# A change to a kernel

A Trainium2 kernel in raw Bass. Each change is traced through the code before it is run; then its result is given, and at the end why.

## The inputs

From the reference program:

~~~python
D_MODEL = 2048
BATCH = 1
SEQ = 512
DEPTH = 1
PLE_DIM = 256
D_FF = 4 * D_MODEL
MIX_WIDTH = D_MODEL
HG_WIDTH = MIX_WIDTH // 2
HG_HEAD_DIM = 128
HG_HEADS = HG_WIDTH // HG_HEAD_DIM
GLA_WIDTH = MIX_WIDTH - HG_WIDTH
GLA_HEADS = 4
GLA_DV = GLA_WIDTH // GLA_HEADS
GLA_DK = GLA_DV // 2
GLA_KEY_WIDTH = GLA_HEADS * GLA_DK
GLA_GATE_RANK = 16
GLA_GATE_NORM = 16.0
CONV_WIDTH = 4
CHUNK = 64
EPS = 1e-6
SPLIT_POINTS = (
    HG_WIDTH,
    2 * HG_WIDTH,
    3 * HG_WIDTH,
    4 * HG_WIDTH,
    4 * HG_WIDTH + GLA_KEY_WIDTH,
    4 * HG_WIDTH + 2 * GLA_KEY_WIDTH,
    4 * HG_WIDTH + 2 * GLA_KEY_WIDTH + GLA_WIDTH,
    4 * HG_WIDTH + 2 * GLA_KEY_WIDTH + 2 * GLA_WIDTH,
)
IN_WIDTH = 4 * HG_WIDTH + 2 * GLA_KEY_WIDTH + 2 * GLA_WIDTH + GLA_GATE_RANK
CONV_CH = 2 * GLA_KEY_WIDTH + GLA_WIDTH
kernel_name = "hgrn2_gla_parallel_hybrid"
_drawn_inputs = setup_inputs
def setup_inputs(seed: int = 0) -> dict:
    key = jax.random.key(seed)
    ks = jax.random.split(key, 24)
    f32 = jnp.float32
    def nrm(k, shape, scale):
        return jax.random.normal(k, shape, f32) * scale
    def gain(k, shape):
        return 1.0 + 0.02 * jax.random.normal(k, shape, f32)
    return {
        "x": nrm(ks[0], (BATCH, SEQ, D_MODEL), 1.0),
        "p": nrm(ks[1], (DEPTH, BATCH, SEQ, PLE_DIM), 1.0),
        "g_mix": gain(ks[2], (DEPTH, D_MODEL)),
        "w_in": nrm(ks[3], (DEPTH, D_MODEL, IN_WIDTH), D_MODEL ** -0.5),
        "lb_logits": nrm(ks[4], (DEPTH, HG_WIDTH), 1.0),
        "g_hg_norm": gain(ks[5], (DEPTH, HG_WIDTH)),
        "conv_w": nrm(ks[6], (DEPTH, CONV_WIDTH, CONV_CH), CONV_WIDTH ** -0.5),
        "w_gla_gate": nrm(ks[7], (DEPTH, GLA_GATE_RANK, GLA_KEY_WIDTH), GLA_GATE_RANK ** -0.5),
        "b_gla_gate": nrm(ks[8], (DEPTH, GLA_KEY_WIDTH), 0.1),
        "g_gla_norm": gain(ks[9], (DEPTH, GLA_WIDTH)),
        "w_out": nrm(ks[10], (DEPTH, MIX_WIDTH, D_MODEL), MIX_WIDTH ** -0.5),
        "g_mlp": gain(ks[11], (DEPTH, D_MODEL)),
        "w_up": nrm(ks[12], (DEPTH, D_MODEL, D_FF), D_MODEL ** -0.5),
        "w_down": nrm(ks[13], (DEPTH, D_FF, D_MODEL), D_FF ** -0.5),
        "g_ple": gain(ks[14], (DEPTH, D_MODEL)),
        "w_pg": nrm(ks[15], (DEPTH, D_MODEL, D_MODEL), D_MODEL ** -0.5),
        "w_pp": nrm(ks[16], (DEPTH, PLE_DIM, D_MODEL), PLE_DIM ** -0.5),
        "g_final": gain(ks[17], (D_MODEL,)),
    }
def setup_inputs(seed=0):
    import zlib
    import numpy as np
    out = dict(_drawn_inputs(seed))
    spreads = {}
    factors = {'g_mix': 2.698,
     'g_hg_norm': 88.39,
     'w_gla_gate': 4.88,
     'b_gla_gate': 41.476,
     'g_gla_norm': 93.001,
     'g_mlp': 11.916,
     'g_ple': 200.0,
     'g_final': 22.337,
     'p': 8.0,
     'w_pg': 8.0,
     'w_pp': 8.0}
    for name, (base, spread) in spreads.items():
        noise = np.random.default_rng([zlib.crc32(name.encode()), seed]).standard_normal(out[name].shape)
        drawn = base * np.exp(spread * noise) if base else spread * noise
        out[name] = __import__('jax').numpy.asarray(drawn.astype(out[name].dtype))
    for name, factor in factors.items():
        out[name] = (out[name] * factor).astype(out[name].dtype)
    return out
~~~

## The kernel

This version passes the check below. Parts that the changes do not touch are left out, as marked.

~~~python
import math
from contextlib import ExitStack
import concourse.bass as bass
from concourse import mybir
F32 = mybir.dt.float32
F32R = mybir.dt.float32r
BF16 = mybir.dt.bfloat16
U8 = mybir.dt.uint8
ALU = mybir.AluOpType
ACT = mybir.ActivationFunctionType
ds = bass.ds
P = 128
S = 512
NT = S // P
D = 2048
KT = D // P
HG_HEADS, GLA_HEADS = 8, 4
# ... lines 18 to 23 left out
FF = 4 * D
# ... lines 25 to 27 left out
CONV = 4
LEVELS = 7
# ... lines 30 to 39 left out
HG_UNITS, GLA_UNITS = 4, 6
U_HG = 0
U_CODE = U_HG + HG_UNITS * HG_HEADS
U_GLA = U_CODE + 1
U_OUT = U_GLA + GLA_UNITS * GLA_HEADS
U_MLP = U_OUT + KT
CH = 8
CHUNKS = FF // P // CH
# ... lines 48 to 53 left out
R_PP = R_MLP + CHUNKS * MLP_RESULTS
R_PG = R_PP + KT
V_CONV, V_MIX, V_MLP, V_PLE, V_FINAL = 0, 64, 80, 96, 112
# ... lines 57 to 63 stand in the diff
        self.gla = kind == "gla"
# ... lines 65 to 79 left out
class Unit:
    def __init__(self, first, per=0, i=0):
        self.first, self.per, self.i = first, per, i
        self.u = first + per * i
        self.slot = first % 2
        self.turn = first // 2 + per // 2 * i
    def next(self):
        return Unit(self.first + 1, self.per, self.i)
def build(nc, x, p, g_mix, w_in, lb_logits, g_hg_norm, conv_w, w_gla_gate, b_gla_gate, g_gla_norm,
# ... lines 89 to 98 left out
    xT_dram = nc.dram_tensor("xT_scratch", (KT, P, S), F32, kind="Internal").ap()
    ctx = ExitStack()
    with ctx:
        def sb(name, shape, dt=F32, stack=None):
            return (stack or ctx).enter_context(nc.sbuf_tensor(name, shape, dt))
        def sem(name):
            return ctx.enter_context(nc.semaphore(name))
        def tile(t, i):
            return t[:, ds(i, 1), :].rearrange("q o s -> q (o s)")
        u_hi = sb("u_hi", [P, KT, S], F32R)
        u_lo = sb("u_lo", [P, KT, S], F32R)
# ... lines 110 to 112 left out
        ident = sb("ident", [P, P])
        ones = sb("ones", [P, P])
        vec1 = sb("vec1", [P, P])
# ... lines 116 to 118 left out
        lb = sb("lb", [P, HG_HEADS])
        minus_one_plus_lb = sb("minus_one_plus_lb", [P, HG_HEADS])
# ... lines 121 to 126 stand in the diff
        y = sb("y", [P, KT, S], stack=reg1)
# ... lines 128 to 130 left out
        x_in = y[:, :, :].rearrange("q (t c) s -> q t (c s)", t=NT)
# ... lines 132 to 135 left out
        zv = mx("zv", [P, 2, S])
        kk = mx("kk", [P, S])
        b = mx("b", [P, S])
        tmp = mx("tmp", [P, 3, S])
        kl = mx("kl", [P, 4, S])
        ql = mx("ql", [P, 4, 256])
        conv_in = mx("conv_in", [P, CONV - 1 + S])
# ... lines 143 to 145 left out
        zg = mx("zg", [P, 2, S])
        ez = mx("ez", [P, S])
        norm = mx("norm", [P, 3, S])
        A = mx("A", [P, NT * S])
# ... lines 150 to 159 stand in the diff
        a_lo = sb("a_lo", [P, CH, S], F32R)
        h = sb("h", [P, KT, S])
        p_hi = sb("p_hi", [P, 2, S], F32R)
        p_lo = sb("p_lo", [P, 2, S], F32R)
        relu = sb("relu", [P, 2, S])
        p_in = relu[:, :, :].rearrange("q a (c d) -> q (a c) d", d=PLE)
        work = sb("work", [P, 2, S])
        norm2 = sb("norm2", [P, 3, S])
        pp = nc.alloc_sbuf_tensor_at("pp", [P, KT, S], F32, offset=region1)
        sum_sq = sb("sum_sq", [P, S])
        sq_tmp = sb("sq_tmp", [P, S])
        tok = sb("tok", [P, 3, NT])
        bank = [ctx.enter_context(nc.psum_tensor(f"bank{i}", [P, S], F32)) for i in range(8)]
        rows_landed, gate_landed, p_landed = sem("rows_landed"), sem("gate_landed"), sem("p_landed")
        x_landed = [sem(f"x_landed{c}") for c in range(NT)]
        xT_stored = [sem(f"xT_stored{c}") for c in range(4)]
        h_landed = [sem(f"h_landed{c}") for c in range(KT // 4)]
        out_stored = sem("out_stored")
        raw_landed = [sem("raw_landed0"), sem("raw_landed1")]
        pool_step, vec_ps, vec_ready, lb_step, lb_exp = (
            sem("pool_step"), sem("vec_ps"), sem("vec_ready"), sem("lb_step"), sem("lb_exp"))
        w_hi_ready, w_lo_ready = sem("w_hi_ready"), sem("w_lo_ready")
        z_done, z_evac = sem("z_done"), sem("z_evac")
# ... lines 183 to 188 stand in the diff
        sig_step, sig_act = sem("sig_step"), sem("sig_act")
        gate_zeroed, alpha_w, alpha_ps, conv_step = (
            sem("gate_zeroed"), sem("alpha_w"), sem("alpha_ps"), sem("conv_step"))
        diff_ready, exp_ready, level_ready = sem("diff_ready"), sem("exp_ready"), sem("level_ready")
        diag_done, scores_done, cross_done, vT_done = (
            sem("diag_done"), sem("scores_done"), sem("cross_done"), sem("vT_done"))
# ... lines 195 to 203 left out
        pg_step, pg_act, hg_ready, turned, outT_placed = (
            sem("pg_step"), sem("pg_act"), sem("hg_ready"), sem("turned"), sem("outT_placed"))
# ... lines 206 to 218 left out
        def row(v, i):
            return v[:, i * P:(i + 1) * P]
# ... lines 221 to 234 stand in the diff
                    sp.compute_val(at * 4)
                if not isinstance(unit.u, int) or unit.u >= 2:
                    sp.wait_ge(w_lo_ready, unit.u - 1)
# ... lines 238 to 242 left out
            def load_square(first, w, i, j):
# ... lines 244 to 254 stand in the diff
            load_hg(first, 3)
            with sp.Fori(1, HG_HEADS) as i:
# ... lines 257 to 263 left out
                    load(hd.unit(j), w_in_k[:, :, ds(col, P)], KT, col)
# ... lines 265 to 273 stand in the diff
            with sp.Fori(2, KT // 2) as i:
# ... lines 275 to 283 left out
            for j in range(2):
                load(Unit(U_PP + j), w_pp_k[:, :, j * D // 2:(j + 1) * D // 2], 2)
# ... lines 286 to 292 stand in the diff
                    sp.wait_ge(tok_scaled, t + 1)
                sp.dma_start(out_tok[:, t, :].rearrange("q (m f) -> q m f", m=KT),
                             h[:, :, t * P:(t + 1) * P]).then_inc(out_stored, 16)
            sp.wait_ge(out_stored, 16 * NT)
        @block.gpsimd
        def _(pool):
            pool.memset(ident[:], 0.0).then_inc(pool_step, 1)
            pool.wait_ge(pool_step, 1)
            pool.affine_select(out=ident[:], in_=ident[:], compare_op=ALU.not_equal, fill=1.0, base=0,
# ... lines 302 to 315 stand in the diff
                n = P // (half if diagonal else 2 * half)
                width = S if diagonal else 256
                m = mask_f[:, 0:width]
                pool.wait_ge(pool_step, step)
                pool.memset(m, 1.0).then_inc(pool_step, 1)
# ... lines 321 to 328 left out
                pool.affine_select(out=m, in_=m, compare_op=ALU.is_ge, fill=0.0, base=0,
                                   pattern=[[0, NT], [-2 * half, n], [0, half]], channel_multiplier=1)\
                    .then_inc(pool_step, 1)
                pool.wait_ge(pool_step, step + 2)
                pool.affine_select(out=m, in_=m, compare_op=ALU.is_ge, fill=0.0, base=half - 1,
                                   pattern=[[0, NT], [2 * half, n], [0, half]], channel_multiplier=-1)\
                    .then_inc(pool_step, 1)
# ... lines 336 to 351 stand in the diff
                pool.tensor_copy(w_gate_h[:], w_gate[:, ds(hd.h * P, P)]).then_inc(alpha_w, 1)
# ... lines 353 to 380 left out
            square_sum(Head("gla", GLA_HEADS - 1))
# ... lines 382 to 402 stand in the diff
                    act.wait_ge(z_done, done)
                act.wait_ge(raw_landed[unit.slot], 16 * unit.turn + 16)
                act.activation(w_hi[:, unit.slot, :], w_raw[:, unit.slot, :], ACT.Copy).then_inc(w_hi_ready, 1)
            def rms_ln_exp(buf, step, count, done, n):
                act.wait_ge(step, count)
                act.activation(buf[1], buf[0], ACT.Ln).then_inc(done, 1)
                act.wait_ge(done, n + 1)
                act.activation(buf[1], buf[1], ACT.Exp, scale=-0.5).then_inc(done, 1)
# ... lines 411 to 434 left out
            def silu(hd, what, j=0):
                n = hd.sigmoid(what, j)
                act.wait_ge(sig_step, SIG_V * n + 1)
                inverse_1_plus_exp(n, -1.0)
# ... lines 439 to 478 left out
            def iteration(hd, prev):
# ... lines 480 to 487 left out
                if prev:
                    square_o(prev)
                if hd.gla:
# ... lines 491 to 498 stand in the diff
                    head_norm(prev)
# ... lines 500 to 502 left out
                level_exps(hd, range(EARLY + 1))
# ... lines 504 to 524 stand in the diff
                iteration(Head("hg", i), Head("hg", i - 1))
            split_hi(Unit(U_CODE + 1), U_CODE)
# ... lines 527 to 529 left out
            last = Head("gla", GLA_HEADS - 1)
            def split_y(tiles):
                for k in tiles:
                    act.activation(u_hi[:, k, :], y[:, k, :], ACT.Copy).then_inc(u_hi_ready, 1)
            act.wait_ge(y_ready, HEADS - 1)
# ... lines 535 to 541 stand in the diff
            square_o(last)
            head_norm(last)
            act.wait_ge(y_ready, HEADS)
            act.wait_ge(z_done, U_OUT)
# ... lines 546 to 554 left out
            for k in range(KT):
# ... lines 556 to 561 left out
                split_h(k, V_MLP)
# ... lines 563 to 572 stand in the diff
                    act.activation(work[:, j % 2, :], relu[:, j % 2, :], ACT.Square)
                    act.activation(a_hi[:, j, :], relu[:, j % 2, :], ACT.Square).then_inc(a_hi_ready, 1)
                for j in range(CH):
                    split_hi(Unit(U_MLP + CH + j + 1, MLP_UNITS, c), R_MLP + MLP_RESULTS * c + CH + 2 * j)
                    if final and j:
# ... lines 578 to 595 stand in the diff
                    split_hi(unit.next(), R_PG + m)
                act.wait_ge(pg_step, 5 * m + 1)
# ... lines 598 to 605 left out
            with act.Fori(0, KT // 2 - 1) as i:
                for j in range(1, 3):
                    gate_slot(Unit(U_PG + j, 2, i), 2 * i + j)
# ... lines 609 to 614 stand in the diff
            t = NT - 1
# ... lines 616 to 618 left out
        def _(v):
# ... lines 620 to 626 left out
            def mean_square(buf, ps, n, step):
                v.tensor_scalar(buf[0], ps, 1.0 / n, EPS, ALU.mult, ALU.add).then_inc(step, 1)
            def refine(buf, out_, step, n, done, count):
                v.wait_ge(done, count)
                v.tensor_tensor(buf[2], buf[1], buf[1], ALU.mult).then_inc(step, 1)
                v.wait_ge(step, n + 1)
                v.tensor_tensor(buf[2], buf[2], buf[0], ALU.mult).then_inc(step, 1)
                v.wait_ge(step, n + 2)
                v.tensor_scalar(buf[2], buf[2], -0.5, 1.5, ALU.mult, ALU.add).then_inc(step, 1)
                v.wait_ge(step, n + 3)
                v.tensor_tensor(out_, buf[1], buf[2], ALU.mult).then_inc(step, 1)
            norm_bufs = [norm[:, i, :] for i in range(3)]
            norm2_bufs = [norm2[:, i, :] for i in range(3)]
            def stream_mean(n, bufs):
# ... lines 641 to 647 stand in the diff
                    .then_inc(sig_step, 1)
                v.wait_ge(sig_step, SIG_V * n + 2)
                v.scalar_tensor_tensor(out=inverse, in0=ez[:], scalar=2.0, in1=inverse, op0=ALU.subtract,
                                       op1=ALU.mult).then_inc(sig_step, 1)
# ... lines 652 to 656 left out
            def apply_silu(hd, what, j, z, scale=1.0):
                refine_inverse(hd.sigmoid(what, j))
                v.scalar_tensor_tensor(out=z, in0=z, scalar=-scale, in1=inverse, op0=ALU.mult, op1=ALU.mult)\
                    .then_inc(sig_step, 1)
# ... lines 661 to 688 left out
            def conv(hd, i, dst, ct):
                n = (4 * hd.h + i) * 4
                tap = lambda j: vec1[:, ds(ct + V_CONV + 16 * j, 1)]
                v.wait_ge(z_evac, hd.unit((0, 1, 2, 3)[i]).u + 1)
                v.tensor_scalar(dst, conv_in[:, CONV - 1:CONV - 1 + S], tap(CONV - 1), None, ALU.mult)\
                    .then_inc(conv_step, 1)
                for j in range(CONV - 1):
                    v.wait_ge(conv_step, n + j + 1)
                    v.scalar_tensor_tensor(out=dst, in0=conv_in[:, j:j + S], scalar=tap(j), in1=dst,
                                           op0=ALU.mult, op1=ALU.add).then_inc(conv_step, 1)
                v.wait_ge(conv_step, n + CONV)
                clamp(hd, "conv", i, dst)
# ... lines 701 to 777 left out
            def iteration(hd, prev):
# ... lines 779 to 781 left out
                if prev:
# ... lines 783 to 791 stand in the diff
                    alpha_in(hd)
# ... lines 793 to 806 left out
                if hd.gla:
# ... lines 808 to 819 stand in the diff
                    apply_silu(hd, "conv", 2, zv[:, 0, :])
                    evacuate(hd.unit(3), conv_in[:, CONV - 1:])
# ... lines 822 to 836 stand in the diff
            v.wait_ge(vec_ps, 1)
            v.tensor_copy(vec1[:], bank[1][:, 0:P])
            v.tensor_copy(vec2[:], bank[1][:, P:P + N_VEC2]).then_inc(vec_ready, 1)
# ... lines 840 to 854 stand in the diff
# ... lines 855 to 859 left out
                if k == 4:
# ... lines 861 to 863 left out
                    v.tensor_tensor(lb_e[:], lb_e[:], lb_r[:], ALU.mult).then_inc(lb_step, 1)
# ... lines 865 to 867 left out
# ... lines 868 to 876 stand in the diff
# ... lines 877 to 881 left out
            def split_y(tiles):
                for k in tiles:
                    v.wait_ge(u_hi_ready, KT + k + 1)
# ... lines 885 to 893 stand in the diff
            head_mean(last)
            head_output(last)
            split_y(range(KT - 2, KT))
# ... lines 897 to 908 stand in the diff
# ... lines 909 to 922 left out
            for f in range(2):
# ... lines 924 to 940 stand in the diff
                    if j >= 2:
                        v.wait_ge(a_hi_ready, CH * c + j - 1)
                    v.scalar_tensor_tensor(out=relu[:, j % 2, :], in0=bank[unit.slot][:, :], scalar=0.0,
                                           in1=rs_u[:], op0=ALU.max, op1=ALU.mult).then_inc(z_evac, 1)
                for j in range(CH):
# ... lines 946 to 949 left out
                    if final and j:
                        split_h(2 * j - 2, V_PLE, 3)
                        split_h(2 * j - 1, V_PLE, 3)
# ... lines 953 to 961 stand in the diff
                if m < 2:
# ... lines 963 to 975 stand in the diff
# ... lines 976 to 978 left out
                v.tensor_tensor(e, bank[(R_PG + unit.first - U_PG) % 2][:, :], rs_u[:], ALU.mult).then_inc(z_evac, 1)
# ... lines 980 to 1011 left out
        def _(pe):
# ... lines 1013 to 1019 left out
            def product(unit, r, bk, between=(), rows=range(KT), read=None):
                pe.wait_ge(w_lo_ready, unit.u + 1)
                if not isinstance(r, int) or r >= 2:
                    pe.wait_ge(z_evac, r - 1)
                for k in rows:
                    if k in between:
                        between[k]()
                    last = tri(bank[bk][:, :], *wtiles(unit, k), u_hi[:, k, :], u_lo[:, k, :], k == 0, k == KT - 1)
                    if read is not None and k < KT - 1:
                        last.then_inc(read, 1)
                if rows[-1] == KT - 1:
                    last.then_inc(z_done, 1)
# ... lines 1032 to 1048 left out
            def late_scores(hd):
# ... lines 1050 to 1056 left out
                pe.matmul(bank[6][:, 3 * P:4 * P], row(kd, 2), row(qd, 3), start=True, stop=True)
# ... lines 1058 to 1063 stand in the diff
                    pe.wait_ge(z_evac, hd.unit(2).u + 1)
                for v in range(hd.vt):
                    for t in range(NT):
                        last = pe.transpose(bank[2 + v][:, t * P:(t + 1) * P], zv[:, v, t * P:(t + 1) * P], ident[:, :])
                last.then_inc(vT_done, 1)
            def outputs(hd):
                pe.wait_ge(level_placed, LEVELS * (hd.H + 1))
                pe.wait_ge(cross_placed, hd.H + 1)
                pe.wait_ge(v_placed, hd.H + 1)
                for v in range(hd.vt):
                    for t in range(NT):
                        last = pe.matmul(bank[2 + 2 * v][:, t * P:S], V[:, t, v * P:(v + 1) * P],
                                         A[:, t * S:3 * P * t + S], start=(t == 0), stop=(t == NT - 1))
                last.then_inc(o_done, 1)
            def square_sums(hd):
                if hd.gla:
                    pe.wait_ge(osq_ready, hd.h + 1)
                else:
                    pe.wait_ge(osq_ready_hg, hd.h + 1)
                pe.matmul(bank[3][:, :], ones[:, :], norm[:, 0, :], start=True, stop=True).then_inc(norm_ps, 1)
            def alpha(hd):
                pe.wait_ge(alpha_w, hd.h + 1)
                pe.wait_ge(z_evac, U_CODE + 1)
# ... lines 1087 to 1098 stand in the diff
                    alpha(hd)
# ... lines 1100 to 1111 left out
            def x_tile(k):
                pe.wait_ge(x_landed[k // 4], 16)
                if k >= 6:
                    pe.wait_ge(xT_copied, k - 5)
                for t in range(NT):
                    last = pe.transpose(bank[2 + k % 6][:, t * P:(t + 1) * P], x_in[:, t, k * P:(k + 1) * P],
                                        ident[:, :])
# ... lines 1119 to 1129 stand in the diff
            with pe.Fori(1, HG_HEADS) as i:
                iteration(Head("hg", i), Head("hg", i - 1))
            product(Unit(U_CODE), U_CODE, U_CODE % 2)
            iteration(Head("gla", 0), Head("hg", HG_HEADS - 1))
# ... lines 1134 to 1145 stand in the diff
                for j in range(2):
# ... lines 1147 to 1149 left out
            for f in range(2):
                for t in range(NT):
                    last_t = pe.transpose(bank[3 + f][:, t * P:(t + 1) * P], p_in[:, t, f * P:(f + 1) * P], ident[:, :])
            last_t.then_inc(turned, 1)
            def mlp_chunk(c, first=False):
# ... lines 1155 to 1158 left out
                        def run():
                            if k == 10:
                                stream_sum(1)
                            pe.wait_ge(u_lo_ready, 2 * KT + k + 1)
# ... lines 1163 to 1192 left out
            def output_tile(slot, m_plus_1):
# ... lines 1194 to 1196 left out
                for t in range(NT):
                    last_t = pe.transpose(bank[3 + slot][:, t * P:(t + 1) * P], work[:, 1, t * P:(t + 1) * P],
# ... lines 1199 to 1203 left out
            with pe.Fori(1, KT // 2) as i:
                for j in range(2):
                    unit = Unit(U_PG + j, 2, i)
                    r = R_PG + j
# ... lines 1208 to 1217 stand in the diff
def kernel(**inputs):
# ... lines 1219 to 1231 left out
~~~

## The check

Each version is built for the chip and then run in the instruction-level simulator with its race detector on. The run must end, and the outputs must be finite and agree with the reference within bounds. A version can fail by a data race, a semaphore race, a deadlock, NaN or inf, wrong values, a read of memory that it has not written, or a refusal by the build. The simulator fills memory that was never written with NaN and refuses most reads of bytes that still belong to an earlier tile. The race detector takes semaphore waits and drains, with what follows from them, as order. Queue order serves between TensorE's matmuls and transposes, except in the row-tile case below; on another engine it does not order a compute instruction's write after an earlier compute instruction's read, whatever the distance. It also counts as data races, when nothing orders them, two engines on one PSUM bank and 32-partition quadrant, reads included; two matmuls from different row tiles of one tiling mode into one bank and quadrant; and two Pool instructions in which different Q7 cores both read or both write the same 16 partitions, the cores being counted from each operand's start partition. A wait on an engine's compute instruction covers its earlier compute instructions. Most reads of SBUF or PSUM bytes last written under another tensor's name are refused, padding included.

## Change 1, to the kernel above

~~~diff
--- before.py
+++ after.py
@@ -57,7 +57,7 @@
 W_HG, W_GLA, W_LB, W_BG = 0, 8, 16, 24
 N_VEC2 = 28
 SIG_V, SIG_A = 4, 3
-POOL_STEPS = 10 + 4 * LEVELS + 3
+POOL_STEPS = 9 + 4 * LEVELS + 3 + 2
 LEVEL_AT = [(3, 0), (3, 256), (4, 0), (4, 256), (5, 0), (5, 256), (6, 0)]
 class Head:
     def __init__(self, kind, h):
@@ -121,6 +121,8 @@
         one_col = sb("one_col", [P, 1])
         ln_scale_col = sb("ln_scale_col", [P, 1])
         ln_shift_col = sb("ln_shift_col", [P, 1])
+        x_sum = sb("x_sum", [P, NT * NT])
+        x_rs = sb("x_rs", [P, 3, NT])
         rs_u = sb("rs_u", [P, S])
         reg1, reg2 = ExitStack(), ExitStack()
         region1 = nc.sbuf_base
@@ -150,10 +152,11 @@
         V = mx("V", [P, NT, 2 * P])
         decay01 = mx("decay01", [P, 1])
         w_gate_h = mx("w_gate_h", [P, P])
-        x_sum_sq, x_sq_tmp = zg[:, 0, :], zg[:, 1, :]
+        x_square = zg[:, 0, :]
+        x_rs_diag = norm[:, 2, :]
         rows1 = norm[:, 0, 0:P]
         rows2 = norm[:, 1, 0:P]
-        mask_f = tmp[:, 0, :]
+        mask_f = V[:, 0:2, :].rearrange("q a c -> q (a c)")
         reg2.close()
         reg1.close()
         a_hi = sb("a_hi", [P, CH, S], F32R)
@@ -183,6 +186,8 @@
         u_hi_ready, u_lo_ready = sem("u_hi_ready"), sem("u_lo_ready")
         u_read = sem("u_read")
         xT_ps, xT_copied, sq_done, sum_done = sem("xT_ps"), sem("xT_copied"), sem("sq_done"), sem("sum_done")
+        x_squared, x_stat_step, x_stat_act = sem("x_squared"), sem("x_stat_step"), sem("x_stat_act")
+        diag_ready, last_squared = sem("diag_ready"), sem("last_squared")
         stat_ps, stat_step, stat_act = sem("stat_ps"), sem("stat_step"), sem("stat_act")
         decay_act, decay_step = sem("decay_act"), sem("decay_step")
         b_ready = sem("b_ready")
@@ -221,14 +226,7 @@
         block = ctx.enter_context(nc.Block())
         @block.sync
         def _(sp):
-            conv_rows = conv_w[0].rearrange("j (c q) -> (j c) q", q=P)
-            sp.dma_start(rows1[0:64, :], conv_rows).then_inc(rows_landed, 16)
-            for at, g in ((V_MIX, g_mix[0]), (V_MLP, g_mlp[0]), (V_PLE, g_ple[0]), (V_FINAL, g_final)):
-                sp.dma_start(rows1[at:at + KT, :], g.rearrange("(c q) -> c q", q=P)).then_inc(rows_landed, 16)
-            for at, n, g in ((W_HG, 8, g_hg_norm[0]), (W_GLA, 8, g_gla_norm[0]), (W_LB, 8, lb_logits[0]),
-                             (W_BG, 4, b_gla_gate[0])):
-                sp.dma_start(rows2[at:at + n, :], g.rearrange("(c q) -> c q", q=P)).then_inc(rows_landed, 16)
-            for c in range(NT):
+            def load_x(c):
                 sp.dma_start(x_in[:, :, c * S:(c + 1) * S], x_tok[:, :, c * S:(c + 1) * S]).then_inc(x_landed[c], 16)
             def load(unit, src, k, at=0):
                 if not isinstance(at, int):
@@ -244,11 +242,15 @@
                 col = (2 * i + j) * P
                 load(Unit(first + j, 2, i), w[:, :, ds(col, P)], KT, col)
             first = Head("hg", 0)
+            load_x(0)
             load_hg(first, 0)
+            for c in range(1, NT):
+                load_x(c)
             load_hg(first, 1)
-            for k in range(KT):
-                sp.wait_ge(xT_copied, k + 1)
-                sp.dma_start(xT_dram[k], kl[:, k % 4, :]).then_inc(xT_stored[k % 4], 16)
+            for c in range(KT // 4):
+                sp.wait_ge(xT_copied, 4 * c + 4)
+                sp.dma_start(xT_dram[4 * c:4 * c + 4].rearrange("k q s -> q k s"), h[:, 4 * c:4 * c + 4, :])\
+                    .then_inc(xT_stored[c], 16)
             sp.wait_ge(gate_zeroed, 1)
             sp.dma_start(w_gate[P - RANK:P, :], w_gla_gate[0]).then_inc(gate_landed, 16)
             load_hg(first, 2)
@@ -265,9 +267,10 @@
             for m in range(3):
                 load_square(U_OUT, w_out_k, m // 2, m % 2)
             sp.wait_ge(vT_done, HEADS)
-            for k in range(KT):
-                sp.wait_ge(xT_stored[k % 4], 16 * (KT // 4))
-                sp.dma_start(h[:, k, :], xT_dram[k]).then_inc(h_landed[k // 4], 16)
+            for c in range(KT // 4):
+                sp.wait_ge(xT_stored[c], 16)
+                sp.dma_start(h[:, 4 * c:4 * c + 4, :], xT_dram[4 * c:4 * c + 4].rearrange("k q s -> q k s"))\
+                    .then_inc(h_landed[c], 16)
             load_square(U_OUT, w_out_k, 1, 1)
             sp.wait_ge(y_ready, HEADS)
             sp.dma_start(p_in[:, :, :], p_tok).then_inc(p_landed, 16)
@@ -286,7 +289,7 @@
             with sp.Fori(0, KT // 2) as i:
                 for j in range(2):
                     load_square(U_PG, w_pg_k, i, j)
-            for t in (3, 0, 1, 2):
+            for t in (0, 3, 1, 2):
                 if t == NT - 1:
                     sp.wait_ge(tok_scaled_act, 1)
                 else:
@@ -302,14 +305,13 @@
                                pattern=[[-1, P]], channel_multiplier=1).then_inc(pool_step, 1)
             pool.memset(ones[:], 1.0).then_inc(pool_step, 1)
             pool.memset(one_col[:], 1.0).then_inc(pool_step, 1)
-            pool.memset(conv_in[:, 0:CONV - 1], 0.0).then_inc(pool_step, 1)
             pool.memset(A[:], 0.0).then_inc(pool_step, 1)
             pool.memset(ln_scale_col[:], 2.0 ** -LN_SHIFT).then_inc(pool_step, 1)
             pool.memset(ln_shift_col[:], -LN_SHIFT * math.log(2.0)).then_inc(pool_step, 1)
             pool.memset(scan_mask[:], 1.0).then_inc(pool_step, 1)
-            pool.wait_ge(pool_step, 9)
+            pool.wait_ge(pool_step, 8)
             pool.memset(scan_mask[:, :].rearrange("q (t c) -> q t c", c=P)[:, :, 0:1], 0.0).then_inc(pool_step, 1)
-            step = 10
+            step = 9
             for lv in range(LEVELS + 1):
                 diagonal = lv == LEVELS
                 half = P if diagonal else 1 << lv
@@ -336,16 +338,14 @@
                 pool.wait_ge(pool_step, step + 3)
                 pool.tensor_copy(masks[:, lv, :], m).then_inc(pool_step, 1)
                 step += 4
-            assert step == POOL_STEPS
-            for k in range(KT):
-                pool.wait_ge(xT_copied, k + 1)
-                if k == 0:
-                    pool.tensor_tensor(x_sum_sq, kl[:, 0, :], kl[:, 0, :], ALU.mult).then_inc(sum_done, 1)
-                    continue
-                pool.wait_ge(sum_done, k)
-                pool.tensor_tensor(x_sq_tmp, kl[:, k % 4, :], kl[:, k % 4, :], ALU.mult).then_inc(sq_done, 1)
-                pool.wait_ge(sq_done, k)
-                pool.tensor_tensor(x_sum_sq, x_sum_sq, x_sq_tmp, ALU.add).then_inc(sum_done, 1)
+            pool.wait_ge(xT_stored[KT // 4 - 1], 16)
+            pool.wait_ge(u_lo_ready, KT)
+            pool.memset(conv_in[:, 0:CONV - 1], 0.0).then_inc(pool_step, 1)
+            pool.wait_ge(xT_stored[KT // 4 - 2], 16)
+            pool.memset(kl[:], 0.0).then_inc(pool_step, 1)
+            assert step + 2 == POOL_STEPS
+            pool.wait_ge(xT_ps, KT)
+            pool.wait_ge(x_squared, NT * NT)
             pool.memset(w_gate, 0.0).then_inc(gate_zeroed, 1)
             def gate_weights(hd):
                 pool.wait_ge(alpha_ps, hd.h)
@@ -382,21 +382,31 @@
             def accumulate(n, t, i, ready, count):
                 pool.wait_ge(ready, count)
                 pool.tensor_tensor(sq_tmp[:], t, t, ALU.mult).then_inc(sq_done, 1)
-                pool.wait_ge(sq_done, (KT - 1) + n * KT + i + 1)
+                pool.wait_ge(sq_done, n * KT + i + 1)
                 pool.tensor_tensor(sum_sq[:], sum_sq[:], sq_tmp[:], ALU.add).then_inc(sum_done, 1)
             for n, (ready, base) in enumerate(((z_evac, R_OUT), (z_evac, R_MLP + (CHUNKS - 1) * MLP_RESULTS + CH),
                                                (pg_step, 0))):
                 per = 5 if n == 2 else 1
-                pool.wait_ge(stat_ps, n + 1)
                 if n == 0:
                     pool.wait_ge(y_ready, HEADS)
-                pool.wait_ge(sum_done, KT * (n + 1) + n)
+                else:
+                    pool.wait_ge(stat_ps, n + 1)
+                    pool.wait_ge(sum_done, (KT + 1) * n)
                 pool.memset(sum_sq[:], 0.0).then_inc(sum_done, 1)
-                with pool.Fori(0, KT) as i:
-                    pool.wait_ge(sum_done, (KT + 1) * (n + 1) + i)
+                with pool.Fori(0, KT - 1 if n == 2 else KT) as i:
+                    pool.wait_ge(sum_done, (KT + 1) * n + 1 + i)
                     accumulate(n, tile(h, i), i, ready, base + (i + 1) * per)
         @block.scalar
         def _(act):
+            def load_rows(rows, at, n, src):
+                act.dma_start(rows[at:at + n, :], src).then_inc(rows_landed, 16)
+            load_rows(rows1, V_MIX, KT, g_mix[0].rearrange("(c q) -> c q", q=P))
+            load_rows(rows1, V_CONV, 64, conv_w[0].rearrange("j (c q) -> (j c) q", q=P))
+            for at, g in ((V_MLP, g_mlp[0]), (V_PLE, g_ple[0]), (V_FINAL, g_final)):
+                load_rows(rows1, at, KT, g.rearrange("(c q) -> c q", q=P))
+            for at, n, g in ((W_HG, 8, g_hg_norm[0]), (W_GLA, 8, g_gla_norm[0]), (W_LB, 8, lb_logits[0]),
+                             (W_BG, 4, b_gla_gate[0])):
+                load_rows(rows2, at, n, g.rearrange("(c q) -> c q", q=P))
             act.preload_act_table_set("natural_log_exp_and_others")
             def split_hi(unit, done):
                 if not isinstance(done, int) or done > 0:
@@ -491,8 +501,6 @@
                     alpha(hd)
                     silu(hd, "conv", 0)
                 else:
-                    if prev is None:
-                        rms_ln_exp((norm[:, 0, :], norm[:, 1, :]), stat_step, 1, stat_act, 0)
                     forget_gate(hd)
                 slot(2)
                 if prev:
@@ -504,21 +512,29 @@
                 if hd.gla:
                     silu(hd, "conv", 2)
                 slot(hd.late - 1)
+                if hd.gla:
+                    silu(hd, "conv", 3)
                 level_exps(hd, range(EARLY + 1, LEVELS))
                 cross_exps(hd)
                 if hd.gla:
                     slot(5)
-                    silu(hd, "conv", 3)
             act.wait_ge(vec_ready, 1)
             for k in range(KT):
                 act.wait_ge(xT_copied, k + 1)
-                act.activation(u_hi[:, k, :], kl[:, k % 4, :], ACT.Identity,
+                act.activation(u_hi[:, k, :], h[:, k, :], ACT.Identity,
                                scale=vec1[:, V_MIX + k:V_MIX + k + 1]).then_inc(u_hi_ready, 1)
                 if k == 1:
                     split_hi(Unit(0), 0)
                 if k == 2:
                     act.wait_ge(lb_step, 1)
                     act.activation(lb_e[:], lb_e[:], ACT.Exp).then_inc(lb_exp, 1)
+                c, t = k // NT, k % NT
+                act.wait_ge(x_landed[c], 16)
+                if k:
+                    act.wait_ge(x_squared, k)
+                act.activation(x_square, x_in[:, t, c * S:(c + 1) * S], ACT.Square,
+                               accum_out=x_sum[:, k:k + 1]).then_inc(x_squared, 1)
+            rms_ln_exp([x_rs[:, i, :] for i in range(3)], x_stat_step, 3, x_stat_act, 0)
             act.wait_ge(lb_step, 5)
             iteration(Head("hg", 0), None)
             with act.Fori(1, HG_HEADS) as i:
@@ -535,7 +551,8 @@
             for k in range(KT - 2):
                 act.wait_ge(u_read, (KT - 1) * (GLA_HEADS - 1) + k + 1)
                 split_y([k])
-            split_hi(Unit(U_OUT + 1), U_OUT)
+                if k == 9:
+                    split_hi(Unit(U_OUT + 1), U_OUT)
             place_cross(last)
             place_values(last)
             output_gates(last)
@@ -563,10 +580,11 @@
             act.wait_ge(turned, 1)
             for f in range(2):
                 act.activation(p_hi[:, f, :], bank[3 + f][:, :], ACT.Copy).then_inc(p_hi_ready, 1)
-            rms_ln_exp((norm2[:, 0, :], norm2[:, 1, :]), stat_step, 6, stat_act, 2)
-            def mlp_chunk(c, final=False):
+            def mlp_chunk(c, first=False, final=False):
                 for j in range(CH):
                     split_hi(Unit(U_MLP + j + 1, MLP_UNITS, c), R_MLP + MLP_RESULTS * c + j)
+                    if first and j == 0:
+                        rms_ln_exp((norm2[:, 0, :], norm2[:, 1, :]), stat_step, 1, stat_act, 0)
                     if j >= 2:
                         act.wait_ge(a_lo_ready, CH * c + j - 1)
                     act.wait_ge(z_evac, R_MLP + j + 1 + MLP_RESULTS * c)
@@ -578,18 +596,22 @@
                         act.wait_ge(z_evac, R_PP - KT + 2 * j)
                         split_h(2 * j - 2, V_PLE)
                         split_h(2 * j - 1, V_PLE)
-            with act.Fori(0, CHUNKS - 1) as c:
+            mlp_chunk(0, first=True)
+            with act.Fori(1, CHUNKS - 1) as c:
                 mlp_chunk(c)
-            mlp_chunk(CHUNKS - 1, True)
+            mlp_chunk(CHUNKS - 1, final=True)
             act.wait_ge(z_evac, R_PP)
             split_h(KT - 2, V_PLE)
             split_h(KT - 1, V_PLE)
             split_hi(Unit(U_PP + 1), R_PP)
-            rms_ln_exp((norm2[:, 0, :], norm2[:, 1, :]), stat_step, 11, stat_act, 4)
             split_hi(Unit(U_PP + 2), R_PP + KT // 2)
+            rms_ln_exp((norm2[:, 0, :], norm2[:, 1, :]), stat_step, 6, stat_act, 2)
             def place_output(slot, m):
                 act.wait_ge(turned, m + 2)
-                act.wait_ge(sq_done, KT - 1 + 2 * KT + m + 1)
+                if isinstance(m, int) and m == KT - 1:
+                    act.wait_ge(last_squared, 1)
+                else:
+                    act.wait_ge(sq_done, 2 * KT + m + 1)
                 act.activation(tile(h, m), bank[3 + slot][:, :], ACT.Copy).then_inc(outT_placed, 1)
             def gate_slot(unit, m, split=True):
                 if split:
@@ -609,6 +631,8 @@
                     place_output((U_PG + j - 1) % 2, 2 * i + (j - 1))
             gate_slot(Unit(UNITS - 1), KT - 1, False)
             place_output((UNITS - 2) % 2, KT - 2)
+            act.wait_ge(pg_step, 5 * KT)
+            act.activation(relu[:, 1, :], h[:, KT - 1, :], ACT.Square).then_inc(last_squared, 1)
             place_output((UNITS - 1) % 2, KT - 1)
             rms_ln_exp((tok[:, 0, :], tok[:, 1, :]), tok_step, 1, tok_act, 0)
             act.wait_ge(tok_step, 5)
@@ -641,7 +665,7 @@
                 v.wait_ge(stat_ps, n + 1)
                 mean_square(bufs, bank[2][:, :], D, stat_step)
             def stream_refine(n, bufs):
-                refine(bufs, rs_u[:], stat_step, 5 * n + 1, stat_act, 2 * n + 2)
+                refine(bufs, rs_u[:], stat_step, 5 * (n - 1) + 1, stat_act, 2 * (n - 1) + 2)
             def refine_inverse(n):
                 v.wait_ge(sig_act, SIG_A * n + SIG_A)
                 v.scalar_tensor_tensor(out=ez[:], in0=ez[:], scalar=1.0, in1=inverse, op0=ALU.add, op1=ALU.mult)\
@@ -783,9 +807,11 @@
                     place_levels(prev, range(EARLY, LEVELS))
                     output_gate(prev)
                 if prev is None:
-                    stream_mean(0, norm_bufs)
-                    stream_refine(0, norm_bufs)
-                    v.wait_ge(stat_step, 5)
+                    v.wait_ge(stat_ps, 1)
+                    v.tensor_copy(rs_u[:], bank[2][:, :]).then_inc(x_stat_step, 1)
+                    v.wait_ge(x_stat_step, 8)
+                    for c in range(KT // 4):
+                        v.wait_ge(xT_stored[c], 16)
                 evacuate(hd.unit(0), conv_in[:, CONV - 1:] if hd.gla else zf[:])
                 slot(1)
                 if hd.gla:
@@ -808,12 +834,11 @@
                     apply_silu(hd, "conv", 1, zq[:], float(P) ** -0.5)
                     evacuate(hd.unit(2), conv_in[:, CONV - 1:])
                     slot(3)
-                elif prev is None:
-                    for c in range(4):
-                        v.wait_ge(xT_stored[c], 16 * (KT // 4))
                 v.wait_ge(sig_step, SIG_V * (hd.operands() + 1))
                 if not hd.gla:
                     v.wait_ge(z_evac, hd.unit(1).u + 1)
+                if prev is None:
+                    v.wait_ge(pool_step, POOL_STEPS)
                 level_products(hd, range(EARLY + 1))
                 if hd.gla:
                     conv(hd, 2, zv[:, 0, :], hd.h * 2 + 8)
@@ -822,15 +847,17 @@
                 else:
                     evacuate(hd.unit(2), zv[:, 0, :])
                 slot(hd.late - 1)
+                if hd.gla:
+                    conv(hd, 3, zv[:, 1, :], hd.h * 2 + 9)
                 place_early(hd)
+                if hd.gla:
+                    apply_silu(hd, "conv", 3, zv[:, 1, :])
                 level_products(hd, range(EARLY + 1, LEVELS))
                 cross_decay(hd)
                 cross_products(hd)
                 if hd.gla:
-                    conv(hd, 3, zv[:, 1, :], hd.h * 2 + 9)
                     evacuate(hd.unit(4), zg[:, 0, :])
                     slot(5)
-                    apply_silu(hd, "conv", 3, zv[:, 1, :])
                     evacuate(hd.unit(5), zg[:, 1, :])
                 else:
                     evacuate(hd.unit(3), zg[:, 0, :])
@@ -840,15 +867,11 @@
             logit = vec2[:, W_LB:W_LB + HG_HEADS]
             for k in range(KT):
                 v.wait_ge(xT_ps, k + 1)
-                if k >= 4:
-                    v.wait_ge(u_hi_ready, k - 3)
-                    v.wait_ge(sum_done, k - 3)
-                    v.wait_ge(xT_stored[k % 4], 16 * (k // 4))
-                v.tensor_copy(kl[:, k % 4, :], bank[2 + k % 6][:, :]).then_inc(xT_copied, 1)
+                v.tensor_copy(h[:, k, :], bank[2 + k % 6][:, :]).then_inc(xT_copied, 1)
                 if k >= 1:
                     split_x = k - 1
                     v.wait_ge(u_hi_ready, split_x + 1)
-                    v.scalar_tensor_tensor(out=u_lo[:, split_x, :], in0=kl[:, split_x % 4, :],
+                    v.scalar_tensor_tensor(out=u_lo[:, split_x, :], in0=h[:, split_x, :],
                                            scalar=vec1[:, V_MIX + split_x:V_MIX + split_x + 1],
                                            in1=u_hi[:, split_x, :].bitcast(F32), op0=ALU.mult,
                                            op1=ALU.subtract).then_inc(u_lo_ready, 1)
@@ -868,9 +891,23 @@
                     v.tensor_scalar(minus_one_plus_lb[:], lb[:], -1.0, None, ALU.add).then_inc(lb_step, 1)
             k = KT - 1
             v.wait_ge(u_hi_ready, KT)
-            v.scalar_tensor_tensor(out=u_lo[:, k, :], in0=kl[:, k % 4, :], scalar=vec1[:, V_MIX + k:V_MIX + k + 1],
+            v.scalar_tensor_tensor(out=u_lo[:, k, :], in0=h[:, k, :], scalar=vec1[:, V_MIX + k:V_MIX + k + 1],
                                    in1=u_hi[:, k, :].bitcast(F32), op0=ALU.mult, op1=ALU.subtract)\
                 .then_inc(u_lo_ready, 1)
+            v.wait_ge(x_squared, NT * NT)
+            for n, width in enumerate((2 * NT, NT)):
+                v.wait_ge(x_stat_step, n)
+                v.tensor_tensor(x_sum[:, 0:width], x_sum[:, 0:width], x_sum[:, width:2 * width], ALU.add)\
+                    .then_inc(x_stat_step, 1)
+            v.wait_ge(x_stat_step, 2)
+            x_rs_bufs = [x_rs[:, i, :] for i in range(3)]
+            mean_square(x_rs_bufs, x_sum[:, 0:NT], D, x_stat_step)
+            refine(x_rs_bufs, x_rs_bufs[1], x_stat_step, 3, x_stat_act, 2)
+            v.wait_ge(x_stat_step, 7)
+            v.wait_ge(pool_step, 2)
+            for t in range(NT):
+                v.tensor_scalar(row(x_rs_diag, t), ident[:], x_rs[:, 1, t:t + 1], None, ALU.mult)\
+                    .then_inc(diag_ready, 1)
             iteration(Head("hg", 0), None)
             with v.Fori(1, HG_HEADS) as i:
                 iteration(Head("hg", i), Head("hg", i - 1))
@@ -885,9 +922,8 @@
                     v.tensor_tensor(u_lo[:, k, :], y[:, k, :], u_hi[:, k, :].bitcast(F32), ALU.subtract)\
                         .then_inc(u_lo_ready, 1)
             last = Head("gla", GLA_HEADS - 1)
-            split_y(range(2))
+            split_y(range(8))
             place_levels(last, range(EARLY, LEVELS))
-            split_y(range(2, 8))
             split_lo(Unit(U_OUT + 1))
             split_y(range(8, KT - 2))
             output_gate(last)
@@ -897,12 +933,12 @@
             def add_to_h(r, bk, m):
                 v.wait_ge(z_done, r + 1)
                 v.tensor_tensor(tile(h, m), tile(h, m), bank[bk][:, :], ALU.add).then_inc(z_evac, 1)
-            v.wait_ge(h_landed[0], 16 * 4)
+            v.wait_ge(h_landed[0], 16)
             add_to_h(R_OUT, R_OUT % 2, 0)
             split_lo(Unit(U_OUT + 2))
             add_to_h(R_OUT + 1, (R_OUT + 1) % 2, 1)
             for c in range(1, KT // 4):
-                v.wait_ge(h_landed[c], 16 * 4)
+                v.wait_ge(h_landed[c], 16)
             with v.Fori(1, KT // 2 - 1) as i:
                 for j in range(2):
                     unit = Unit(U_OUT + j, 2, i)
@@ -924,17 +960,18 @@
                 v.wait_ge(p_hi_ready, f + 1)
                 v.tensor_tensor(p_lo[:, f, :], bank[3 + f][:, :], p_hi[:, f, :].bitcast(F32), ALU.subtract)\
                     .then_inc(p_lo_ready, 1)
-            stream_mean(1, norm2_bufs)
-            stream_refine(1, norm2_bufs)
-            v.wait_ge(stat_step, 10)
             def a_low(c, j):
                 v.wait_ge(a_hi_ready, CH * c + j + 1)
                 v.tensor_tensor(a_lo[:, j, :], work[:, j % 2, :], a_hi[:, j, :].bitcast(F32), ALU.subtract)\
                     .then_inc(a_lo_ready, 1)
-            def mlp_chunk(c, final=False):
+            def mlp_chunk(c, first=False, final=False):
                 for j in range(CH):
                     unit = Unit(U_MLP + j, MLP_UNITS, c)
                     split_lo(unit.next())
+                    if first and j == 0:
+                        stream_mean(1, norm2_bufs)
+                        stream_refine(1, norm2_bufs)
+                        v.wait_ge(stat_step, 5)
                     if j >= 1:
                         a_low(c, j - 1)
                     v.wait_ge(z_done, R_MLP + j + MLP_RESULTS * c + 1)
@@ -953,9 +990,10 @@
                     for m in range(2):
                         r = R_MLP + CH + 2 * j + m
                         add_to_h(r + MLP_RESULTS * c, r % 2, 2 * j + m)
-            with v.Fori(0, CHUNKS - 1) as c:
+            mlp_chunk(0, first=True)
+            with v.Fori(1, CHUNKS - 1) as c:
                 mlp_chunk(c)
-            mlp_chunk(CHUNKS - 1, True)
+            mlp_chunk(CHUNKS - 1, final=True)
             for m in range(KT):
                 v.wait_ge(z_done, R_PP + m + 1)
                 v.tensor_copy(pp[:, m, :], bank[(R_PP + m) % 2][:, :]).then_inc(z_evac, 1)
@@ -963,13 +1001,11 @@
                     split_h(KT - 2 + m, V_PLE, 3)
                 if m == 2:
                     split_lo(Unit(U_PP + 1))
-                if m == 4:
-                    stream_mean(2, norm2_bufs)
-                if m == 6:
-                    stream_refine(2, norm2_bufs)
                 if m == 9:
                     split_lo(Unit(U_PP + 2))
-            v.wait_ge(stat_step, 15)
+            stream_mean(2, norm2_bufs)
+            stream_refine(2, norm2_bufs)
+            v.wait_ge(stat_step, 10)
             def gate_slot(unit, m, split):
                 if split:
                     split_lo(unit.next())
@@ -1058,6 +1094,7 @@
                 pe.matmul(bank[7][:, 0:2 * P], row(kd, 3), qd[:, P:3 * P], start=True, stop=True)
                 pe.matmul(bank[7][:, 2 * P:4 * P], row(kd, 1), qd[:, P:3 * P], start=True, stop=True)\
                     .then_inc(cross_done, 1)
+            def values(hd):
                 if hd.gla:
                     pe.wait_ge(sig_step, SIG_V * (hd.sigmoid("conv", 3) + 1))
                 else:
@@ -1087,12 +1124,15 @@
                 pe.wait_ge(level_placed, LEVELS * hd.H)
                 pe.matmul(bank[5][:, :], w_gate_h[:, :], code, start=True, stop=True).then_inc(alpha_ps, 1)
             def stream_sum(n):
-                pe.wait_ge(sum_done, KT * (n + 1) + n)
-                pe.matmul(bank[2][:, :], ones[:, :], sum_sq[:, :] if n else x_sum_sq, start=True, stop=True).then_inc(stat_ps, 1)
+                pe.wait_ge(sum_done, (KT + 1) * n)
+                pe.matmul(bank[2][:, :], ones[:, :], sum_sq[:, :], start=True, stop=True).then_inc(stat_ps, 1)
             def iteration(hd, prev, between=()):
+                if prev:
+                    between = {4: lambda: values(prev)}
                 product(hd.unit(0), hd.unit(0).u, hd.unit(0).slot, between)
                 if prev is None:
-                    stream_sum(0)
+                    pe.wait_ge(diag_ready, NT)
+                    pe.matmul(bank[2][:, :], ones[:, :], x_rs_diag, start=True, stop=True).then_inc(stat_ps, 1)
                 if prev:
                     outputs(prev)
                 if hd.gla:
@@ -1119,11 +1159,11 @@
                 last.then_inc(xT_ps, 1)
             def ahead_of(k):
                 def run():
-                    if k + 6 < KT:
-                        x_tile(k + 6)
+                    if k + 4 < KT:
+                        x_tile(k + 4)
                     pe.wait_ge(u_lo_ready, k + 1)
                 return run
-            for k in range(6):
+            for k in range(4):
                 x_tile(k)
             pe.wait_ge(pool_step, 3)
             iteration(Head("hg", 0), None, {k: ahead_of(k) for k in range(KT)})
@@ -1134,12 +1174,18 @@
             with pe.Fori(1, GLA_HEADS) as i:
                 iteration(Head("gla", i), Head("gla", i - 1))
             last = Head("gla", GLA_HEADS - 1)
-            y_tile = lambda k: lambda: pe.wait_ge(u_lo_ready, KT + k + 1)
+            def y_tile(k):
+                def run():
+                    if k == 4:
+                        values(last)
+                    if k == 8:
+                        outputs(last)
+                    pe.wait_ge(u_lo_ready, KT + k + 1)
+                return run
             others, own = range(KT - 2), range(KT - 2, KT)
             first, second = (Unit(U_OUT), U_OUT, U_OUT % 2), (Unit(U_OUT + 1), U_OUT + 1, (U_OUT + 1) % 2)
             product(*first, {k: y_tile(k) for k in others}, others)
-            outputs(last)
-            product(*second, {6: lambda: square_sums(last)}, others)
+            product(*second, {1: lambda: square_sums(last)}, others)
             product(*first, {k: y_tile(k) for k in own}, own)
             product(*second, (), own)
             with pe.Fori(1, KT // 2) as i:
@@ -1208,10 +1254,12 @@
                     product(unit, r + 2 * i, r % 2)
                     output_tile(1 - unit.slot, 2 * i + j)
             output_tile((UNITS - 1) % 2, KT)
-            pe.wait_ge(sum_done, KT * 4 + 3)
+            pe.wait_ge(sum_done, (KT + 1) * 3 - 1)
+            pe.wait_ge(last_squared, 1)
             for t in range(NT):
-                last_t = pe.matmul(bank[2][:, t:t + 1], sum_sq[:, t * P:(t + 1) * P], ones[:, 0:1],
-                                   start=True, stop=True)
+                pe.matmul(bank[2][:, t:t + 1], sum_sq[:, t * P:(t + 1) * P], ones[:, 0:1], start=True, stop=False)
+                last_t = pe.matmul(bank[2][:, t:t + 1], relu[:, 1, t * P:(t + 1) * P], ones[:, 0:1],
+                                   start=False, stop=True)
             last_t.then_inc(stat_ps, 1)
 _INS = ["x", "p", "g_mix", "w_in", "lb_logits", "g_hg_norm", "conv_w", "w_gla_gate", "b_gla_gate", "g_gla_norm",
         "w_out", "g_mlp", "w_up", "w_down", "g_ple", "w_pg", "w_pp", "g_final"]
~~~

### Trace

1. Hunks in order.
 - `POOL_STEPS` becomes 9+28+3+2. New `x_sum`, `x_rs`; `x_square` = zg[0]; `x_rs_diag` = norm[2]; `mask_f` moves from tmp to V. Five new semaphores.
 - SP: row loads move to ACT; x loads reordered; xT is stored from `h` in four 4-tile DMAs and reloaded in four; final store order changes.
 - Pool: conv_in memset moves late, kl memset added, x square sums removed, `sum_done`/`sq_done` renumbered, third pass takes 15 tiles.
 - ACT: x squares with `accum_out`, conv 3 silu earlier, `rms_ln_exp` moved and renumbered, `last_squared`.
 - DVE: copies into `h`, row statistics, diagonals, conv 3 earlier, stats moved.
 - PE: `values` split from `late_scores`, diagonal matmul, x lead 6 to 4, `outputs(last)` inside the first output product, final two-part sums.

2. Pool count. One memset leaves the head, so the pre-mask count is 9, and `wait_ge(pool_step, 8)` covers the scan_mask memset. The loop formerly went 10 to 41, so 31 steps; now 9 to 40, plus conv_in and kl is 42 = 9+28+3+2. The assert holds. `pool_step` 2 (ident) and 3 (ones) keep their meaning.

3. Does `h` share bytes with live early data? `h` follows a_hi and a_lo (16 KiB each) after `reg1.close()`, so it begins 32 KiB past region1, where y ends, and covers the early mx buffers. x_in is y, hence disjoint from it. Printed mx sizes from zv to conv_in total 28 KiB and a little, and the used zf and zq bring conv_in to the tail of `h`; zg, norm, A and V come after. Moving mask_f from tmp to V, and conv_in's memset late, fits this. The exact offsets rest on left-out lines.

4. Who frees `h` before head 0 writes zf, b, tmp? DVE executes `v.wait_ge(x_stat_step, 8)` and all four `xT_stored[c]` at 16 before the first `evacuate`. ACT's reads of h end at u_hi_ready 16, which DVE waited on; DVE's own reads precede the waited rs_u copy. Pool's conv_in memset waits xT_stored[3] and u_lo_ready 16; the kl memset adds xT_stored[2]. kl spans 8 KiB starting at least 16 KiB into `h`, so tiles 8 onward. DVE waits `POOL_STEPS` before `level_products`. Closed.

5. x statistics. k = 4c+t, so x_sum column k is chunk c, token tile t. Width 8: columns 0-7 += 8-15; width 4: 0-3 += 4-7, giving one sum per t. x_stat_step: 1, 2, mean 3, refine 4 to 7, rs_u copy 8. ACT's rms waits 3; refine waits x_stat_act 2. Each x_square overwrite waits `x_squared, k`. ones^T times the diagonal blocks puts rs[t*128+j] in every partition of column t*128+j. DVE waits ident at 2; PE waits `diag_ready, NT`. Bank 2's last x tile was copied before the diagonals. The values are right.

6. Can the start stall with only four x tiles ahead? `product` waits w_lo_ready 1 before ahead_of(0) issues tile 4, so DVE must do split_lo(Unit(0)) by k = 3. ACT makes w_hi at k == 1. The DVE split line is left out; what follows it is `if k == 4`, so nothing printed puts it later. Tile k reuses bank 2+k%6 after `xT_copied, k - 5`, unaffected. ACT at k = 2 emits u_hi 3 before waiting on lb_step, leaving DVE able to pass k = 3.

7. Row loads: nine DMAs, as formerly, all on rows_landed; rows1 is filled 0-127, rows2 0-27. Only the full total means completion, and it is unchanged.

8. Does delaying `values` break PSUM or zv? values(prev) now runs at k = 4 of the next head's unit 0 product. DVE's next zv write follows `evacuate(hd.unit(0))`, which waits that product's z_done, later on PE than the transposes. The Trainium skill's TensorE page says matmuls complete in program order. Banks 2 and 3: for gla, the sig_step wait covers conv 3's final product, still after `place_early`, which reads levels 0 and 1 from bank 3. For hg only bank 2 is written (a single v). outputs(prev) waits v_placed after that. PE reaches k = 4 with weights split in the preceding slot, so ACT's wait for vT_done is answered.

9. conv 3 earlier: its input is evacuated before `slot(late-1)`; the sigmoid order conv 2, conv 3 and conv_step order 0 to 3 are retained. ACT's silu needs only the DVE clamp ahead of place_early. The shared inverse and ez state is the one conv 2 used between the same two level groups. Closed.

10. Tail of heads. PE at k = 0-3 needs u_lo 17-20: DVE now runs split_y(range(8)) first, fed by ACT's loop; u_read reaches 60 against a largest wait of 59. At k = 4 values(last). At k = 8 outputs(last) needs level_placed 84 (DVE after the eight splits, no need of tile 8), and cross/v placed, which ACT does after its 14-tile loop. Within that loop `split_hi(Unit(U_OUT+1), U_OUT)` needs z_done 57, already met. square_sums at k = 1 of the second product follows o_done. No cycle. SP's h reload waits vT_done 12, now later, hence no earlier overwrite.

11. Counts. sum_done: 1+16 = 17, 34, then 35+15 = 50; stream_sum waits 17 and 34, final wait 17*3-1 = 50. sq_done reaches 16, 32, 47; place_output(14) waits 47, and m = 15 waits last_squared. stat_ps: 1 diagonal, 2, 3, then the final 4. stat_step: 1-5, 6-10, ACT waits 1 and 6 with stat_act bases 0 and 2. Chunk 0's rms comes at j = 0, after PE's stream_sum at k = 10 of that product, before the relu that needs rs_u.

12. Final sums. ACT waits pg_step 80, then squares h[15] into relu[1], whose earlier users lie behind that chain; PE waits last_squared. Per column t, a start=True matmul and a start=False matmul run consecutively. The Trainium skill's PSUM page says first_mm clears bits, not data, across the bank; columns already summed keep their values, and the second matmul finds its own bit set. Place_output(15) overwrites h[15] only after last_squared.

13. Stores: four separate xT_stored and h_landed semaphores at 16 each, with matching `k q s -> q k s` views with 128 partitions outermost. SBUF growth is 112 bytes plus padding.

14. No fault is found. The riskiest new access is `h` holding xT over the head buffers, closed by DVE's waits on all `xT_stored[c]` and by `v.wait_ge(pool_step, POOL_STEPS)`. What stays open is the left-out place of split_lo(Unit(0)) and the exact mx offsets; the forecast is a pass.

Verdict before the run: it passes the check (chance of passing: 80 in 100).

### Result

The version passed the check.

## Why change 1 passed

A near version failed with a data race:

~~~text
RaceCondition: Single-core race (core 0)
WRITE(conv_in) without proper synchronization with prior op READ(h) which is DVE instruction #40, but this WRITE is only synchronized with DVE instructions through #38.
[cut]
~~~

From that version to this one:

~~~diff
--- before.py
+++ after.py
@@ -58,5 +58,5 @@
 N_VEC2 = 28
 SIG_V, SIG_A = 4, 3
-POOL_STEPS = 10 + 4 * LEVELS + 3
+POOL_STEPS = 9 + 4 * LEVELS + 3 + 2
 LEVEL_AT = [(3, 0), (3, 256), (4, 0), (4, 256), (5, 0), (5, 256), (6, 0)]
 class Head:
@@ -340,6 +340,9 @@
                 step += 4
             pool.wait_ge(xT_stored[KT // 4 - 1], 16)
+            pool.wait_ge(u_lo_ready, KT)
             pool.memset(conv_in[:, 0:CONV - 1], 0.0).then_inc(pool_step, 1)
-            assert step + 1 == POOL_STEPS
+            pool.wait_ge(xT_stored[KT // 4 - 2], 16)
+            pool.memset(kl[:], 0.0).then_inc(pool_step, 1)
+            assert step + 2 == POOL_STEPS
             pool.wait_ge(xT_ps, KT)
             pool.wait_ge(x_squared, NT * NT)
@@ -835,4 +838,6 @@
                 if not hd.gla:
                     v.wait_ge(z_evac, hd.unit(1).u + 1)
+                if prev is None:
+                    v.wait_ge(pool_step, POOL_STEPS)
                 level_products(hd, range(EARLY + 1))
                 if hd.gla:
~~~

The easiest place to break was the reuse of `h`, which holds xT, by the head buffers that share its bytes. Pool's `pool.memset(conv_in[:, 0:CONV - 1], 0.0)` overwrites some of those bytes while three parties may still read them: the SP store, ACT's `u_hi` pass and DVE's `u_lo` splits.

`pool.wait_ge(xT_stored[KT // 4 - 1], 16)` covers the store of tiles 12 to 15. That store waits only for `xT_copied` 16, so it orders DVE's copy of tile 15. DVE reads `h` again after that copy, in the splits of tiles 14 and 15. `pool.wait_ge(u_lo_ready, KT)` orders the memset after split 15. As split 15 itself follows `v.wait_ge(u_hi_ready, KT)`, ACT's reads are covered too.

The near version had only the first wait. Its message says the write to `conv_in` was ordered through DVE #38, while the read of `h` was #40. Likely #38 is the copy of tile 15 and #40 its split, since not all of DVE's lines and of the buffer offsets are printed. The rule comes from the check: off TensorE, a compute instruction's write must be ordered after an earlier compute instruction's read of the same bytes by a semaphore wait or drain, or by what follows from them.

What the `kl` memset, added in the same place, prevents alone is not run.

On a chip. No chip run of this version is shown, and a pass in the simulator leaves that open.

The trace in hindsight. The forecast was right. Step 4 decided it: it lists both Pool waits, `xT_stored[3]` and `u_lo_ready` 16, ahead of the `conv_in` memset. It does not say why the first is insufficient, and step 14 names DVE's waits as the closing lines instead.

One clause of step 10 is not shown: it calls `z_done` 57 "already met" at the moved `split_hi(Unit(U_OUT+1), U_OUT)`. At `if k == 9` ACT has waited only for `u_read` 55, and `product` raises `z_done` only at a product's last row. ACT may therefore wait there, and the pass shows only that this wait ends.

The counts recompute: 9 + 28 + 3 + 2 = 42; `sum_done` 17, 34, 50; `sq_done` 47; `x_stat_step` 8.

Step 3 and the tile range in step 4 rest on left-out buffer lines. Step 6 rests on the unseen place of `split_lo` for unit 0, and step 9 on the unseen `slot`. The pass settles for the simulator the two doubts left open in step 14, the split's place and the buffer offsets.

To carry over. When a staging tensor is moved onto bytes that later buffers reuse, check that the first overwrite waits for every reader's last read, not only for the outgoing store: a store's completion orders the copy that fed it, not later reads of the same tile by the copying engine.
